# A change to a kernel

A Trainium2 kernel in raw Bass. Each change is traced through the code before it is run; then its result is given, and at the end why.

## The inputs

From the reference program:

~~~python
D_MODEL = 1024
BATCH = 1
SEQ = 512
DEPTH = 1
DEC_BATCH = 1
DEC_SEQ = 64
PAST_LEN = 512
CHUNK = 64
HEAD_DIM = 64
A_HEADS = 8
A_KV_HEADS = 2
A_GROUP = A_HEADS // A_KV_HEADS
WINDOW = 128
WIN_CHUNKS = WINDOW // CHUNK
B_HEADS = 4
D_FF = 2816
ROPE_THETA = 10000.0
RMS_EPS = 1e-6
Q_BLOCK = 128
A_Q_COLS = A_HEADS * HEAD_DIM
A_KV_COLS = A_KV_HEADS * HEAD_DIM
B_QK_COLS = 2 * B_HEADS * HEAD_DIM
B_V_COLS = B_HEADS * 2 * HEAD_DIM
IN_COLS = A_Q_COLS + 2 * A_KV_COLS + 2 * B_QK_COLS + B_V_COLS
MIX_WIDTH = A_Q_COLS + B_V_COLS
SCALE = HEAD_DIM ** -0.5
NEG = -1e30
kernel_name = "hybrid_swa_sink_diff_attn_macaron_step"
~~~

The reference program's inputs, by name, type and shape:

~~~text
x_prompt: float32 [1, 512, 1024]
x_sample: float32 [1, 64, 1024]
cache_a_k: float32 [1, 1, 128, 2, 64]
cache_a_v: float32 [1, 1, 128, 2, 64]
cache_b_k: float32 [1, 1, 512, 8, 64]
cache_b_v: float32 [1, 1, 512, 4, 128]
ffn1_norm: float32 [1, 1024]
ffn1_w_gate: float32 [1, 1024, 2816]
ffn1_w_up: float32 [1, 1024, 2816]
ffn1_w_down: float32 [1, 2816, 1024]
mix_norm: float32 [1, 1024]
w_in: float32 [1, 1024, 2304]
attn_sinks: float32 [1, 8]
lambda_q1: float32 [1, 64]
lambda_k1: float32 [1, 64]
lambda_q2: float32 [1, 64]
lambda_k2: float32 [1, 64]
subln_norm: float32 [1, 128]
w_out: float32 [1, 1024, 1024]
ffn2_norm: float32 [1, 1024]
ffn2_w_gate: float32 [1, 1024, 2816]
ffn2_w_up: float32 [1, 1024, 2816]
ffn2_w_down: float32 [1, 2816, 1024]
final_norm: float32 [1024]
~~~

## The kernel

This version passes the check below. Parts that the changes do not touch are left out, as marked.

~~~python
import concourse.bass as bass
import numpy as np
from concourse import mybir
from contextlib import ExitStack
FP32 = mybir.dt.float32
FP32R = mybir.dt.float32r
ALU = mybir.AluOpType
ACT = mybir.ActivationFunctionType
AX = mybir.AxisListType
P = 128
D_MODEL, D_FF = 1024, 2816
SEQ, DEC = 512, 64
TOK = SEQ + DEC
HALF = TOK // 2
CHUNK, HEAD = 64, 64
PAST, A_PAST = 512, 128
KD = D_MODEL // P
KF = D_FF // P
CHUNK_F = KF // 2
PLAIN = 4
KH = KD // 2
PAIRS = 4
B_HEADS = 4
SEQ_TILES = SEQ // P
TOK_TILES = SEQ_TILES + 1
V_COLS = 640
V_HALF = V_COLS // 2
V_K = KD // 2
RAW_SLOTS = 3
RAW_WIDTH = 2 * KD * P
PART = KH * P
PARTS = 7
EPS = 1e-6
NEG = -1e30
SCALE = HEAD ** -0.5
LAM_INIT = 0.2
BANK = 512
TILES = ["ka", "qa0", "qa1", "qa2", "qa3"] + [f"{n}b{h}" for h in range(B_HEADS) for n in "kq"]
FILL_START, FILL_A, FILL_B, LEAD = 3, (2, 2, 2, 2.5), (3.2, 3.2, 3.2, 3.2), 2
V_BLOCKS = 4
def make_counts():
    loads, groups, units, split_after = {}, {}, {}, []
    at = [0, 0, 0]
    def place(key, n_groups, n_units):
        loads[key], groups[key], units[key] = at
        at[0] += 1
        at[1] += n_groups
        at[2] += n_units
        split_after.append(at[1])
    for ffn in range(2):
# ... lines 51 to 67 left out
LOAD, GROUP, UNIT, SPLIT_AFTER = make_counts()
FFN1_UNITS = UNIT[("v", 0)]
SPLIT_X, SPLIT_Y, SPLIT_Z = 0, 2176, 1024
def split_base(key):
    kind = key[0]
    if kind == "qk" and key[1] == len(TILES) - 1:
        return SPLIT_Z
    return (SPLIT_X, SPLIT_Y)[key[-1] % 2]
# ... lines 76 to 78 left out
        _, ffn, f, part = key
# ... lines 80 to 83 left out
        _, ffn, c, d = key
# ... lines 85 to 93 left out
    return UNIT[("out", d - 2)] + 1 if d >= 2 else UNIT[("qk", len(TILES) - 3 + d)] + 1
GENERIC = [("v", c) for c in range(V_BLOCKS)] + [("qk", b) for b in range(len(TILES))]
GENERIC += [("out", d) for d in range(KD)] + [("gu", 1, 0, 0), ("gu", 1, 0, 1)]
def two_on(key):
    return GENERIC[GENERIC.index(key) + 2]
def block_width(key):
    if key[0] == "v":
        return V_K * V_HALF
    return CHUNK_F * P if key[0] == "dn" else KD * P
WARM_UP = 12
Y_GP = 2
def make_schedule():
    units, rounds = [], []
    for t in range(PAIRS):
        units += [("A", t, 0), ("A", t, 1), ("As", t, 0)]
    for h in range(B_HEADS):
        units += [("Bs", h, 0)] + [("B", h, i) for i in range(SEQ_TILES)] + [("L", h, 0)]
    events, done, owed, ended = [], [0], [0], [False]
    steps = (len(TILES) + 1) * KD - 1
    def step():
        heads = sum(e[0] == "L" for e in events)
        if done[0] >= min(steps, len(TILES) * KD + PAIRS + heads):
            return False
        events.append(("k", done[0] // KD, done[0] % KD))
        done[0] += 1
        return True
    def fill(n):
        owed[0] += n
        if events[-1][0] != "k" and ended[0]:
            ended[0] = False
            return
        while owed[0] >= 1 and step():
            owed[0] -= 1
            if done[0] % KD == 0:
                ended[0] = True
                break
    def score(n):
        kind, t, _ = units[n]
        last = TILES.index(f"qa{t}" if kind[0] == "A" else f"qb{t}")
        while done[0] < (last + 1) * KD + LEAD and step():
            owed[0] = max(owed[0] - 1, 0)
        events.append(("S", n))
# ... lines 136 to 146 left out
        for part in range(parts):
# ... lines 148 to 172 left out
UNITS, ROUNDS, EVENTS = make_schedule()
def leaves_after(n, part):
    kind, _, i = UNITS[n]
    return kind[1:] == "s" or (kind == "A" and i == 1 and part == 1) or (kind == "B" and i == SEQ_TILES - 1)
def hybrid_step(nc, a, o):
    stack = ExitStack()
    with stack:
        def sb(name, shape, dt=FP32, where=stack):
            return where.enter_context(nc.sbuf_tensor(name, shape, dt))
        def sem(name):
            return stack.enter_context(nc.semaphore(name))
# ... lines 184 to 187 left out
        rrow = sb("rrow", [P, TOK])
        sq = sb("sq", [P, TOK])
        ssq = sb("ssq", [P, TOK])
        ones = sb("ones", [P, P])
        eps = sb("eps", [P, 1])
        gains = sb("gains", [P, 4, KD])
        with ExitStack() as ffn_mem:
            c_hi = sb("c_hi", [P, KH, PARTS, HALF], FP32R, ffn_mem)
            c_lo = sb("c_lo", [P, KH, PARTS, HALF], FP32R, ffn_mem)
            h_hi = sb("h_hi", [P, CHUNK_F, TOK], FP32R, ffn_mem)
            h_lo = sb("h_lo", [P, CHUNK_F, TOK], FP32R, ffn_mem)
            comb = sb("comb", [P, 2 * KH, HALF], FP32, ffn_mem)
            gate = sb("gate", [P, TOK], FP32, ffn_mem)
            up = sb("up", [P, TOK], FP32, ffn_mem)
            snap_g = sb("snap_g", [P, 2, 2, HALF], FP32, ffn_mem)
            snap_u = sb("snap_u", [P, 2, HALF], FP32, ffn_mem)
        w_sum = comb[:].rearrange("p c n -> p (c n)")[:, 0:4 * PART].rearrange("p (s n) -> p s n", s=4)
        X_AT = CHUNK_F - KD
        with ExitStack() as att_mem:
            def am(name, shape, dt=FP32):
                return sb(name, shape, dt, att_mem)
            u_hi = am("u_hi", [P, KD, TOK], FP32R)
            u_lo = am("u_lo", [P, KD, TOK], FP32R)
            mix_hi = am("mix_hi", [P, KD, TOK], FP32R)
            k_all_b = am("k_all_b", [P, B_HEADS, PAST + DEC])
            k_b = am("k_b", [P, 2, SEQ])
            v_new = am("v_new", [P, TOK_TILES, V_COLS])
            v_past_b = am("v_past_b", [P, SEQ_TILES, BANK])
            probs = am("probs", [P, 2, 2 * BANK])
            trig = am("trig", [P, 2, TOK])
            q_a = am("q_a", [P, 2, SEQ])
            q_b = am("q_b", [P, 2, SEQ])
            probs_t = am("probs_t", [P, 2, BANK])
            ident = am("ident", [P, P])
            mix_lo = am("mix_lo", [P, KD, TOK], FP32R)
            o_b = am("o_b", [P, 2, TOK_TILES, P])
            sq_o = am("sq_o", [P, TOK_TILES, P])
            k_a = am("k_a", [P, SEQ])
            q_diag = am("q_diag", [P, 2, P])
            k_all_a = am("k_all_a", [P, A_PAST + DEC])
            v_past_a = am("v_past_a", [P, P])
            small = am("small", [P, 16 + 4 + 1 + 4 * HEAD])
            ident2 = am("ident2", [P, DEC])
            diag = am("diag", [P, DEC])
            st = am("st", [P, 2, 8, 4])
# ... lines 233 to 240 left out
        acc = stack.enter_context(nc.psum_tensor("acc", [P, 8, BANK], FP32))
        NORM_BANK, FINAL_BANK = 6, 0
# ... lines 243 to 251 left out
        comb_ready = sem("comb_ready")
        chi_ready = sem("chi_ready")
        c_ready = sem("c_ready")
# ... lines 255 to 259 left out
        ssq_zero = sem("ssq_zero")
        sq_ready = sem("sq_ready")
        ssq_added = sem("ssq_added")
        uhi_ready = sem("uhi_ready")
        u_ready = sem("u_ready")
# ... lines 265 to 311 left out
        def norms_u(phase):
            return KD * phase
        T_BANK, O_BANK = 6, 7
        V_BANK = [0, 1, 2, 3, 7]
        V_SUM_BANK, TOK_SUM_BANK = 4, 6
        A_BANK, B_BANK, C_BANK = (0, 4), (1, 5), (2, 6)
        PRODUCTS = ((A_BANK, 0), (C_BANK, 3), (A_BANK, 4), (B_BANK, 1), (A_BANK, 5), (C_BANK, 2), (A_BANK, 6))
        P1, P5, P6, P2, P7, P3, P4 = range(PARTS)
        def side(f):
            return (f - PLAIN if f < CHUNK_F else f - CHUNK_F) % 2
        def pairs_before(ffn, f):
            return (KF - PLAIN) * ffn + f - PLAIN
        def down_bank(d):
            return 4 + 2 * (d % 2)
        def sums_free(ffn, f):
            if f == PLAIN:
                return UNIT[("gu", ffn, PLAIN - 1, 0)] + 1, UNIT[("gu", ffn, PLAIN - 1, 1)] + 1
            if f == CHUNK_F:
                return UNIT[("dn", ffn, 0, KD - 2)] + 1, UNIT[("dn", ffn, 0, KD - 1)] + 1
            former = UNIT[("st", ffn, f - 1)]
            return former + P2 + 1, former + P3 + 1
        def first_of_chunk(f):
            return f in (PLAIN, CHUNK_F)
        def last_of_chunk(f):
            return f % CHUNK_F == CHUNK_F - 1
        def part_cols(n):
            return slice(n * PART, (n + 1) * PART)
        def tile_bank(b):
            return T_BANK if b == 1 else 0
        def tile_users(b):
            name = TILES[b]
            return [n for n, u in enumerate(UNITS) if u[0] != "L" and (
                name == "ka" and u[0][0] == "A" or name == f"qa{u[1]}" and u[0][0] == "A"
                or name[1] == "b" and int(name[2]) == u[1] and u[0][0] == "B")]
# ... lines 346 to 356 left out
        def wait_outputs_left(pe, n):
            if UNITS[n][0][0] == "A":
                pe.wait_ge(mix_ready, mix_count[n])
            else:
                pe.wait_ge(o_copied, copy_count[n])
        def mix_tile(n):
            return UNITS[n][1] + (PAIRS if UNITS[n][0] == "L" else 0)
        def pair(n):
            return 2 + 2 * (order_at[n] % 2)
        def wait_scores_banks(pe, n):
            if order_at[n] < 2:
                return
            former = bank_order[order_at[n] - 2]
            if UNITS[former][0] == "L":
                pe.wait_ge(mix_ready, mix_count[former])
            else:
                pe.wait_ge(exp_done, score_at[former] + 1)
        @block.sync
        def _(sp):
            def load_block(key, src, width):
                at = LOAD[key]
                if at >= RAW_SLOTS:
                    sp.wait_ge(split_ready, SPLIT_AFTER[at - RAW_SLOTS])
                sp.dma_start(raw[at % RAW_SLOTS][:, 0:width], src).then_inc(raw_in[at % RAW_SLOTS], 16)
            def load_gate_up(ffn, f, part):
                load_block(("gu", ffn, f, part), a[("w1gu", "w2gu")[ffn]][f, :, part, :], KD * P)
# ... lines 383 to 453 left out
        def _(pe):
            def block_ready(key):
                pe.wait_ge(split_ready, GROUP[key] + 1)
            def feature_products(bank, base, k_in_block, hi, lo, k, first, last, token_halves=(0, 1)):
                col = base + k_in_block * P
                for n, (w_part, x_part) in enumerate(((w_hi, hi), (w_hi, lo), (w_lo, hi))):
                    for t in token_halves:
                        m = nc.tensor.matmul(acc[:, bank + t, 0:HALF], w_part[:, col:col + P],
                                             x_part[:, k, t * HALF:(t + 1) * HALF],
                                             start=first and n == 0, stop=last and n == 2)
                return m
            def norm_sums(norm, bank):
                pe.wait_ge(ssq_added, KD * (norm + 1))
                for t in range(2):
                    m = nc.tensor.matmul(acc[:, bank + t, 0:HALF], ones[:], ssq[:, t * HALF:(t + 1) * HALF],
                                         start=True, stop=True)
                m.then_inc(sum_done, 1)
            def gate_up_block(ffn, f, part):
# ... lines 472 to 474 left out
                if f >= 2:
                    pe.wait_ge((g_out, u_out)[part], KF * ffn + f - 1)
                elif ffn and f == 0:
                    pe.wait_ge(res_ready, 2 * KD - 1 + part)
                elif f == 1 and part == 1:
                    pe.wait_ge(rms_done, NORMS_BEFORE[ffn] + 1)
                for k in range(KD):
                    if f == 0 and part == 0:
                        pe.wait_ge(u_ready, norms_u(2 * ffn) + k + 1)
                    if f == 0 and part == 1 and k == 2:
                        norm_sums(2 * ffn, NORM_BANK)
                    m = feature_products(bank, split_base(key), k, h_hi, h_lo, X_AT + k, k == 0, k == KD - 1)
                m.then_inc(block_used, 1)
            def wait_pair_banks(ffn, f, n):
                if n not in (P1, P5, P2):
                    return
                if f in (PLAIN, PLAIN + 1):
                    pe.wait_ge(u_out, KF * ffn + f - 1)
                elif f == CHUNK_F + 1:
# ... lines 494 to 500 left out
            def pair_products(ffn, f):
                group = GROUP[("st", ffn, f)]
                snaps = 4 * pairs_before(ffn, f)
                for n, (banks, c) in enumerate(PRODUCTS):
                    pe.wait_ge(split_ready, group + {P1: 2, P5: 1, P6: 1, P2: 2, P7: 3, P3: 3, P4: 4}[n])
                    wait_pair_banks(ffn, f, n)
                    if n in (P6, P7, P3, P4):
                        pe.wait_ge(snapped, snaps + {P6: 1, P3: 2, P7: 3, P4: 4}[n])
                    for k in range(KH):
                        if f == PLAIN:
                            pe.wait_ge(c_ready, KH * ffn + k + 1)
                        col = n * PART + k * P
                        for e, (w_part, x_part) in enumerate(((w_hi, c_hi), (w_hi, c_lo), (w_lo, c_hi))):
# ... lines 514 to 517 left out
            def wait_down_bank(ffn, c, d):
                last = CHUNK_F * (c + 1) - 1
                if d == 0:
                    pe.wait_ge(c21_out, pairs_before(ffn, last - 1) + 1)
                if d < 2:
                    pe.wait_ge(g_out, KF * ffn + last)
                elif c == 0:
                    pe.wait_ge(half_added, KD * ffn + d - 1)
                else:
                    pe.wait_ge(res_ready, DOWNS_BEFORE[ffn] + d - 1)
            def down_block(ffn, c, d):
                key = ("dn", ffn, c, d)
                block_ready(key)
                wait_down_bank(ffn, c, d)
                for k in range(CHUNK_F):
                    if d == 0:
                        pe.wait_ge(h_ready, KF * ffn + CHUNK_F * c + k + 1)
                    m = feature_products(down_bank(d), split_base(key), k, h_hi, h_lo, k, k == 0, k == CHUNK_F - 1)
                m.then_inc(block_used, 1)
            def ffn(ffn_no):
                for f in range(KF):
                    if f < PLAIN:
                        gate_up_block(ffn_no, f, 0)
                        gate_up_block(ffn_no, f, 1)
                    else:
                        pair_products(ffn_no, f)
                    if last_of_chunk(f):
                        c = f // CHUNK_F
                        for d in range(KD - (1 if ffn_no and c else 0)):
                            down_block(ffn_no, c, d)
            def last_down_block():
                key = ("dn", 1, 1, KD - 1)
                block_ready(key)
                wait_down_bank(1, 1, KD - 1)
                for t in range(2):
                    for k in range(CHUNK_F):
                        if t == 1 and k == 6:
                            final_sums(0)
                        m = feature_products(down_bank(KD - 1), split_base(key), k, h_hi, h_lo, k, k == 0,
                                             k == CHUNK_F - 1, (t,))
                    m.then_inc(last_half, 1)
                final_sums(1)
            def final_sums(t):
                bank = FINAL_BANK + t
                tok = slice(t * HALF, (t + 1) * HALF)
                if t == 0:
                    pe.wait_ge(ssq_added, KD * 4 - 1)
                nc.tensor.matmul(acc[:, bank, 0:HALF], ones[:], ssq[:, tok], start=True, stop=False)
                pe.wait_ge(last_sq, t + 1)
                nc.tensor.matmul(acc[:, bank, 0:HALF], ones[:], sq[:, tok], start=False, stop=True).then_inc(sum_done, 1)
# ... lines 568 to 694 left out
            def heads_back(n):
                h = UNITS[n][1]
                wait_scores_banks(pe, n)
                pe.wait_ge(ob_ready, h + 1)
                bank = pair(n)
                for tt in range(SEQ_TILES):
                    nc.tensor.transpose(acc[:, bank, tt * P:(tt + 1) * P], o_b[:, h % 2, tt, :], ident[:])
                nc.tensor.transpose(acc[:, bank + 1, 0:DEC], o_b[0:DEC, h % 2, SEQ_TILES, :],
                                    ident[0:DEC, 0:DEC]).then_inc(ob_turned, 1)
# ... lines 704 to 750 left out
        def _(act):
            def hi_cols(cols, src, key, n_used):
                act.wait_ge(raw_in[LOAD[key] % RAW_SLOTS], 16 * (LOAD[key] // RAW_SLOTS + 1))
                if n_used:
                    act.wait_ge(block_used, n_used)
                nc.scalar.activation(cols, src, ACT.Copy).then_inc(hi_ready, 1)
            def hi_block(key):
                base, width = split_base(key), block_width(key)
                hi_cols(w_hi[:, base:base + width], raw[LOAD[key] % RAW_SLOTS][:, 0:width], key, split_free(key))
            def hi_sums(ffn, f, half):
                act.wait_ge(sum_ready, 4 * pairs_before(ffn, f) + 3 + half)
                first = (P5, P7)[half]
                if f == CHUNK_F or f == PLAIN:
                    act.wait_ge(block_used, sums_free(ffn, f)[half])
                else:
                    act.wait_ge(block_used, UNIT[("st", ffn, f - 1)] + (P6, P3)[half] + 1)
                nc.scalar.activation(w_hi[:, first * PART:(first + 2) * PART].rearrange("p (s n) -> p s n", s=2),
                                     w_sum[:, 2 * half:2 * half + 2, :], ACT.Copy).then_inc(hi_ready, 1)
            def hi_a1(ffn, f):
                key = ("st", ffn, f)
                n_used = sums_free(ffn, f)[0]
                hi_cols(w_hi[:].rearrange("p (s n) -> p s n", s=PARTS)[:, P1:P2 + 1:P2 - P1, :],
                        raw[LOAD[key] % RAW_SLOTS][:, 0:2 * PART].rearrange("p (s n) -> p s n", s=2), key, n_used)
            def hi_a22(ffn, f):
                key = ("st", ffn, f)
                n_used = sums_free(ffn, f)[1] if first_of_chunk(f) else UNIT[("st", ffn, f - 1)] + PARTS
                hi_cols(w_hi[:, part_cols(P4)], raw[LOAD[key] % RAW_SLOTS][:, 3 * PART:4 * PART], key, n_used)
            def square(d):
                if d >= 2:
                    act.wait_ge(ssq_added, d - 1)
                nc.scalar.activation((sq, up)[d % 2][:], res[:, d, :], ACT.Square).then_inc(sq_ready, 1)
            def rms(count, bank):
                act.wait_ge(sum_done, count + 1)
                nc.scalar.activation(rrow[:, :].rearrange("p (t n) -> p t n", t=2), acc[:, bank:bank + 2, 0:HALF],
                                     ACT.Sqrt, scale=1.0 / D_MODEL, bias=eps[:, 0:1]).then_inc(rms_done, 1)
            def u_hi_part(norm, d):
                nc.scalar.activation((u_hi[:, d, :] if norm == 1 else h_hi[:, X_AT + d, :]), res[:, d, :], ACT.Copy,
                                     scale=gains[:, norm, d:d + 1]).then_inc(uhi_ready, 1)
            act.wait_ge(gains_in, 16)
            act.wait_ge(set_up, 2)
# ... lines 791 to 799 left out
                square(d)
            def silu(ffn_no, f):
                act.wait_ge(g_out, KF * ffn_no + f + 1)
                nc.scalar.activation(gate[:], gate[:], ACT.Silu).then_inc(silu_done, 1)
            def hidden_hi(ffn_no, f):
                act.wait_ge(h_full, KF * ffn_no + f + 1)
                nc.scalar.activation(h_hi[:, f % CHUNK_F, :], up[:], ACT.Copy).then_inc(hhi_ready, 1)
            def comb_hi(ffn_no, j):
                act.wait_ge(comb_ready, KH * ffn_no + j + 1)
                nc.scalar.activation(c_hi[:, j, 0, :], comb[:, 0, :], ACT.Copy)
                nc.scalar.activation(c_hi[:, j, 1:PARTS, :], comb[:, 2:PARTS + 1, :], ACT.Copy).then_inc(chi_ready, 1)
            def plain_gate_up(ffn_no, f):
                if f + 1 < PLAIN:
                    hi_block(("gu", ffn_no, f + 1, 0))
                if f == 0:
                    rms(NORMS_BEFORE[ffn_no], NORM_BANK)
                silu(ffn_no, f)
                if ffn_no and f == 0:
                    act.wait_ge(k_stored[B_HEADS - 1], 16)
                    act.wait_ge(bs_stored, 16)
                comb_hi(ffn_no, f)
                if f + 1 < PLAIN:
                    hi_block(("gu", ffn_no, f + 1, 1))
                    hidden_hi(ffn_no, f)
                else:
                    hi_sums(ffn_no, PLAIN, 0)
                    hi_a1(ffn_no, PLAIN)
            def snap(to, ffn_no, f, n):
                act.wait_ge(block_used, UNIT[("st", ffn_no, f)] + n + 1)
                nc.scalar.activation(to, acc[:, PRODUCTS[n][0][side(f)], 0:HALF], ACT.Copy).then_inc(snapped, 1)
            def take_c21(ffn_no, f):
                act.wait_ge(block_used, UNIT[("st", ffn_no, f)] + PARTS)
                act.wait_ge(h_ready, KF * ffn_no + f)
                nc.scalar.activation(up[:, 0:HALF], acc[:, A_BANK[side(f)], 0:HALF], ACT.Copy).then_inc(c21_out, 1)
            def pair_period(ffn_no, f):
                first, last = first_of_chunk(f), last_of_chunk(f)
# ... lines 836 to 857 left out
                else:
# ... lines 859 to 861 left out
                    hi_block(("dn", ffn_no, f // CHUNK_F, 1))
            def residual_next(norm, d, count):
                act.wait_ge(res_ready, count + d + 1)
                act.wait_ge(ssq_added, KD * norm + d)
                if norm < 3:
                    u_hi_part(norm, d)
                nc.scalar.activation(sq[:], res[:, d, :], ACT.Square).then_inc(sq_ready, 1)
            def ffn(ffn_no):
                for f in range(KF):
# ... lines 871 to 976 left out
            def root(n):
                h = UNITS[n][1]
                act.wait_ge(ss_ready, h + 1)
                nc.scalar.activation(ss_o[:, 1, h % 2, 0:TOK_TILES], ss_o[:, 0, h % 2, 0:TOK_TILES], ACT.Sqrt,
                                     scale=1.0 / P, bias=eps[:, 0:1]).then_inc(ss_root, 1)
            def mix_hi_b(n):
                h = UNITS[n][1]
                act.wait_ge(ob_turned, h + 1)
                act.wait_ge(coef_ready, 1)
                bank = pair(n)
                nc.scalar.activation(mix_hi[:, PAIRS + h, 0:SEQ], acc[:, bank, :], ACT.Copy, scale=lam[:, 6:7])
                nc.scalar.activation(mix_hi[:, PAIRS + h, SEQ:TOK], acc[:, bank + 1, 0:DEC], ACT.Copy,
                                     scale=lam[:, 6:7]).then_inc(mixhi_ready, 1)
# ... lines 990 to 1020 left out
        def _(dve):
            chain = [0]
            def then(ins):
                chain[0] += 1
                ins.then_inc(dv, 1)
                dve.wait_ge(dv, chain[0])
            def lo_cols(cols, src, hi, group):
                dve.wait_ge(hi_ready, group + 1)
                return nc.vector.tensor_tensor(cols, src, hi.bitcast(FP32), ALU.subtract).then_inc(split_ready, 1)
            def lo_block(key):
                base, width = split_base(key), block_width(key)
                lo_cols(w_lo[:, base:base + width], raw[LOAD[key] % RAW_SLOTS][:, 0:width],
                        w_hi[:, base:base + width], GROUP[key])
            def lo_sums(ffn, f, half):
                cols = slice((P5, P7)[half] * PART, ((P5, P7)[half] + 2) * PART)
                lo_cols(w_lo[:, cols], w_sum[:, 2 * half:2 * half + 2, :].rearrange("p s n -> p (s n)"), w_hi[:, cols],
                        GROUP[("st", ffn, f)] + 2 * half)
            def lo_a1(ffn, f):
                key = ("st", ffn, f)
                parts = slice(P1, P2 + 1, P2 - P1)
                lo_cols(w_lo[:].rearrange("p (s n) -> p s n", s=PARTS)[:, parts, :],
                        raw[LOAD[key] % RAW_SLOTS][:, 0:2 * PART].rearrange("p (s n) -> p s n", s=2),
                        w_hi[:].rearrange("p (s n) -> p s n", s=PARTS)[:, parts, :], GROUP[key] + 1)
            def lo_a22(ffn, f):
                key = ("st", ffn, f)
                lo_cols(w_lo[:, part_cols(P4)], raw[LOAD[key] % RAW_SLOTS][:, 3 * PART:4 * PART],
                        w_hi[:, part_cols(P4)], GROUP[key] + 3)
            def weight_sums(ffn, f):
                key = ("st", ffn, f)
                made = 4 * pairs_before(ffn, f)
                dve.wait_ge(raw_in[LOAD[key] % RAW_SLOTS], 16 * (LOAD[key] // RAW_SLOTS + 1))
                if f == PLAIN:
                    dve.wait_ge(c_ready, KH * (ffn + 1))
                else:
                    dve.wait_ge(split_ready, GROUP[("st", ffn, f - 1)] + 3)
                a11, a12, a21, a22 = (raw[LOAD[key] % RAW_SLOTS][:, n * PART:(n + 1) * PART] for n in range(4))
                s1, s2, s3, s4 = (w_sum[:, n, :] for n in range(4))
                nc.vector.tensor_tensor(s1, a21, a22, ALU.add).then_inc(sum_ready, 1)
                nc.vector.tensor_tensor(s3, a11, a21, ALU.subtract).then_inc(sum_ready, 1)
                dve.wait_ge(sum_ready, made + 1)
                nc.vector.tensor_tensor(s2, s1, a11, ALU.subtract).then_inc(sum_ready, 1)
                dve.wait_ge(sum_ready, made + 3)
                nc.vector.tensor_tensor(s4, a12, s2, ALU.subtract).then_inc(sum_ready, 1)
            def u_lo_part(norm, d):
                hi, lo = (u_hi[:, d, :], u_lo[:, d, :]) if norm == 1 else (h_hi[:, X_AT + d, :], h_lo[:, X_AT + d, :])
                nc.vector.scalar_tensor_tensor(out=lo, in0=res[:, d, :], scalar=gains[:, norm, d:d + 1],
                                               in1=hi.bitcast(FP32), op0=ALU.mult,
                                               op1=ALU.subtract).then_inc(u_ready, 1)
            nc.vector.memset(ones[:], 1.0).then_inc(set_up, 1)
            nc.vector.memset(eps[:], EPS).then_inc(set_up, 1)
            dve.wait_ge(gains_in, 16)
            for d in range(KD):
                dve.wait_ge(uhi_ready, d + 1)
                u_lo_part(0, d)
                if d == 0 or d == KD - 1:
                    lo_block(("gu", 0, 0, min(d, 1)))
            def halves(t):
                return t.rearrange("p (t n) -> p t n", t=2)
            def gate_out(ffn_no, f):
                dve.wait_ge(block_used, UNIT[("gu", ffn_no, f, 0)] + 1)
                bank = 4 * (f % 2)
                nc.vector.tensor_tensor(halves(gate[:, :]), acc[:, bank:bank + 2, 0:HALF], halves(rrow[:, :]),
                                        ALU.mult).then_inc(g_out, 1)
            def up_out(ffn_no, f):
                dve.wait_ge(block_used, UNIT[("gu", ffn_no, f, 1)] + 1)
                if f:
                    dve.wait_ge(h_ready, KF * ffn_no + f)
                bank = 4 * (f % 2) + 2
                nc.vector.tensor_tensor(halves(up[:, :]), acc[:, bank:bank + 2, 0:HALF], halves(rrow[:, :]),
                                        ALU.mult).then_inc(u_out, 1)
            def hidden(ffn_no, f):
                dve.wait_ge(u_out, KF * ffn_no + f + 1)
                dve.wait_ge(silu_done, KF * ffn_no + f + 1)
                if f >= PLAIN:
                    dve.wait_ge(c21_out, pairs_before(ffn_no, f) + 1)
                nc.vector.tensor_tensor(up[:], up[:], gate[:], ALU.mult).then_inc(h_full, 1)
            def hidden_lo(ffn_no, f):
                dve.wait_ge(h_full, KF * ffn_no + f + 1)
                dve.wait_ge(hhi_ready, KF * ffn_no + f + 1)
                nc.vector.tensor_tensor(h_lo[:, f % CHUNK_F, :], up[:], h_hi[:, f % CHUNK_F, :].bitcast(FP32),
                                        ALU.subtract).then_inc(h_ready, 1)
            def combine(ffn_no, j):
                if ffn_no or j:
                    dve.wait_ge(c_ready, KH * ffn_no + j)
                for e in range(2):
                    m = nc.vector.scalar_tensor_tensor(out=comb[:, 2 * e:2 * e + 2, :].rearrange("p c n -> p (c n)"),
                                                       in0=res[:, j + KH * e, :],
                                                       scalar=gains[:, 2 * ffn_no, j + KH * e:j + KH * e + 1],
                                                       in1=rrow[:], op0=ALU.mult, op1=ALU.mult)
                then(m)
                then(nc.vector.tensor_tensor(comb[:, 4:7:2, :], comb[:, 1:4:2, :], comb[:, 0:2, :], ALU.subtract))
                then(nc.vector.tensor_tensor(comb[:, 5, :], comb[:, 3, :], comb[:, 4, :], ALU.subtract))
                nc.vector.tensor_tensor(comb[:, 7, :], comb[:, 2, :], comb[:, 5, :], ALU.subtract).then_inc(comb_ready, 1)
            def combine_lo(ffn_no, j):
                dve.wait_ge(chi_ready, KH * ffn_no + j + 1)
                dve.wait_ge(comb_ready, KH * ffn_no + j + 1)
                nc.vector.tensor_tensor(c_lo[:, j, 0, :], comb[:, 0, :], c_hi[:, j, 0, :].bitcast(FP32), ALU.subtract)
                nc.vector.tensor_tensor(c_lo[:, j, 1:PARTS, :], comb[:, 2:PARTS + 1, :],
                                        c_hi[:, j, 1:PARTS, :].bitcast(FP32), ALU.subtract).then_inc(c_ready, 1)
            def plain_gate_up(ffn_no, f):
                if f + 1 < PLAIN:
                    lo_block(("gu", ffn_no, f + 1, 0))
                if f == 0:
                    dve.wait_ge(rms_done, NORMS_BEFORE[ffn_no] + 1)
                    nc.vector.reciprocal(rrow[:], rrow[:]).then_inc(r_ready, 1)
                    dve.wait_ge(r_ready, NORMS_BEFORE[ffn_no] + 1)
                gate_out(ffn_no, f)
                combine(ffn_no, f)
                if f + 1 < PLAIN:
                    up_out(ffn_no, f)
                    lo_block(("gu", ffn_no, f + 1, 1))
                    hidden(ffn_no, f)
                    combine_lo(ffn_no, f)
                    hidden_lo(ffn_no, f)
                else:
                    combine_lo(ffn_no, f)
                    weight_sums(ffn_no, PLAIN)
                    lo_sums(ffn_no, PLAIN, 0)
                    lo_a1(ffn_no, PLAIN)
            def take_c22(ffn_no, f):
                dve.wait_ge(snapped, 4 * pairs_before(ffn_no, f) + 4)
                dve.wait_ge(h_ready, KF * ffn_no + f)
                nc.vector.tensor_tensor(up[:, HALF:TOK], snap_u[:, 0, :], snap_u[:, 1, :], ALU.add).then_inc(u_out, 1)
            def take_c1(ffn_no, f):
                dve.wait_ge(block_used, UNIT[("st", ffn_no, f)] + P3 + 1)
                dve.wait_ge(h_full, KF * ffn_no + f)
                bank = B_BANK[side(f)]
                nc.vector.tensor_tensor(halves(gate[:, :]), acc[:, bank:bank + 2, 0:HALF], snap_g[:, f % 2],
                                        ALU.add).then_inc(g_out, 1)
            def pair_period(ffn_no, f):
                first, last = first_of_chunk(f), last_of_chunk(f)
# ... lines 1152 to 1172 left out
                else:
                    hidden(ffn_no, f)
                    hidden_lo(ffn_no, f)
                    lo_block(("dn", ffn_no, f // CHUNK_F, 1))
            def next_u(norm, d):
                dve.wait_ge(uhi_ready, norms_u(norm) + d + 1)
                u_lo_part(norm, d)
            def ffn(ffn_no):
# ... lines 1181 to 1237 left out
            def take_projection(b):
                dve.wait_ge(block_used, UNIT[("qk", b)] + 1)
                if b == 0:
                    dve.wait_ge(trig_ready, 2)
                else:
                    dve.wait_ge(rope_done, b)
                src = acc[:, tile_bank(b):tile_bank(b) + 2, 0:HALF]
                nc.vector.stream_shuffle(halves(turned[:, :]), src,
                                         [(i + 16) % 32 for i in range(32)]).then_inc(turn_done, 1)
                nc.vector.tensor_tensor(halves(rope_x[:, :]), src, halves(trig[:, 0, :]),
                                        ALU.mult).then_inc(x_out, 1)
# ... lines 1249 to 1330 left out
            def head_squares(n):
                t = UNITS[n][1]
                dve.wait_ge(o_squared, 2 * t + 2)
                nc.vector.tensor_reduce(ss_o[:, 0, t % 2, 0:TOK_TILES], sq_o[:], AX.X,
                                        ALU.add).then_inc(ss_ready, 1)
            def head_norm(n):
                h = UNITS[n][1]
                head_squares(n)
                dve.wait_ge(ss_root, h + 1)
                then(nc.vector.reciprocal(ss_o[:, 2, h % 2, 0:TOK_TILES], ss_o[:, 1, h % 2, 0:TOK_TILES]))
                for tt in range(TOK_TILES):
                    m = nc.vector.tensor_scalar(o_b[:, h % 2, tt, :], o_b[:, h % 2, tt, :],
                                                ss_o[:, 2, h % 2, tt:tt + 1], None, ALU.mult)
                m.then_inc(ob_ready, 1)
            def heads_back(n):
                h = UNITS[n][1]
                bank = pair(n)
                dve.wait_ge(mixhi_ready, h + 1)
                nc.vector.scalar_tensor_tensor(out=mix_lo[:, PAIRS + h, 0:SEQ], in0=acc[:, bank, :], scalar=lam[:, 6:7],
                                               in1=mix_hi[:, PAIRS + h, 0:SEQ].bitcast(FP32), op0=ALU.mult,
                                               op1=ALU.subtract)
                nc.vector.scalar_tensor_tensor(out=mix_lo[:, PAIRS + h, SEQ:TOK], in0=acc[:, bank + 1, 0:DEC],
                                               scalar=lam[:, 6:7], in1=mix_hi[:, PAIRS + h, SEQ:TOK].bitcast(FP32),
                                               op0=ALU.mult, op1=ALU.subtract).then_inc(mix_ready, 1)
            for event in EVENTS:
                if event[0] == "k" and event[2] == KD - 1 and event[1] < len(TILES):
# ... lines 1357 to 1370 left out
            for d in range(KD):
# ... lines 1372 to 1374 left out
                nc.vector.tensor_tensor(halves(res[:, d, :]), acc[:, bank:bank + 2, 0:HALF], halves(res[:, d, :]),
                                        ALU.add).then_inc(res_ready, 1)
                next_u(2, d)
            dve.wait_ge(bs_stored, 16)
# ... lines 1379 to 1381 left out
            for t in range(2):
                tok = slice(t * HALF, (t + 1) * HALF)
                dve.wait_ge(last_half, t + 1)
                nc.vector.scalar_tensor_tensor(out=res[:, KD - 1, tok], in0=acc[:, down_bank(KD - 1) + t, 0:HALF], scalar=0.5,
                                               in1=res[:, KD - 1, tok], op0=ALU.mult, op1=ALU.add).then_inc(res_ready, 1)
                dve.wait_ge(rms_done, NORMS_BEFORE[1] + 2 + t)
                nc.vector.reciprocal(rrow[:, tok], rrow[:, tok]).then_inc(final_r, 1)
# ... lines 1389 to 1394 left out
        @block.gpsimd
        def _(gp):
            steps = [0]
            def then(ins):
                steps[0] += 1
                ins.then_inc(gp_step, 1)
                gp.wait_ge(gp_step, steps[0])
            def clear_sums(norm):
                nc.gpsimd.memset(ssq[:], 0.0).then_inc(ssq_zero, 1)
                gp.wait_ge(ssq_zero, norm + 1)
            def sums(norm):
                gp.wait_ge(sum_done, SUMS_BEFORE[norm])
                clear_sums(norm)
                with gp.Fori(0, KD - 1 if norm == 3 else KD) as d:
                    gp.wait_ge(sq_ready, KD * norm + d + 1)
                    gp.wait_ge(ssq_added, KD * norm + d)
                    nc.gpsimd.tensor_tensor(ssq[:], ssq[:], sq[:], ALU.add).then_inc(ssq_added, 1)
            clear_sums(0)
            with gp.Fori(0, KD // 2) as i:
                for j in range(2):
                    gp.wait_ge(sq_ready, 2 * i + j + 1)
                    gp.wait_ge(ssq_added, 2 * i + j)
                    nc.gpsimd.tensor_tensor(ssq[:], ssq[:], (sq, up)[j][:], ALU.add).then_inc(ssq_added, 1)
            sums(1)
            gp.wait_ge(block_used, FFN1_UNITS)
            nc.gpsimd.memset(q_diag[:], 0.0).then_inc(zeroed, 1)
            gp.wait_ge(r_ready, 3)
            gp.wait_ge(consts_in, 48)
            for c in range(2):
                nc.gpsimd.tensor_tensor(trig[:, c, :], trig[:, c, :], rrow[:], ALU.mult).then_inc(trig_ready, 1)
            gp.wait_ge(trig_ready, 2)
            gp.wait_ge(zeroed, 1)
            for b, name in enumerate(TILES):
                gp.wait_ge(turn_done, b + 1)
                then(nc.gpsimd.tensor_tensor(turned[:], turned[:], trig[:, 1, :], ALU.mult))
                gp.wait_ge(x_out, b + 1)
                if name == "ka":
                    nc.gpsimd.tensor_tensor(k_a[:], rope_x[:, 0:SEQ], turned[:, 0:SEQ], ALU.add)
                    m = nc.gpsimd.tensor_tensor(k_all_a[:, A_PAST:A_PAST + DEC], rope_x[:, SEQ:TOK],
                                                turned[:, SEQ:TOK], ALU.add)
                else:
# ... lines 1436 to 1438 left out
                    if former:
                        gp.wait_ge(scores_done, max(score_at[n] for n in former) + 1)
                    if name[0] == "k":
                        if int(name[2]) >= 2:
                            gp.wait_ge(k_stored[int(name[2]) - 2], 16)
                        nc.gpsimd.tensor_tensor(k_b[:, slot, :], rope_x[:, 0:SEQ], turned[:, 0:SEQ], ALU.add)
                        m = nc.gpsimd.tensor_tensor(k_all_b[:, int(name[2]), PAST:PAST + DEC], rope_x[:, SEQ:TOK],
                                                    turned[:, SEQ:TOK], ALU.add)
                    else:
# ... lines 1448 to 1451 left out
                        if before:
                            gp.wait_ge(scores_done, max(score_at[n] for n in before) + 1)
                        for e in range(2):
                            rows = slice(HEAD * e, HEAD * e + HEAD)
# ... lines 1456 to 1459 left out
                m.then_inc(rope_done, 1)
                gp.wait_ge(rope_done, b + 1)
            sums(2)
            sums(3)
            gp.wait_ge(y_scaled, Y_GP)
            for part in range(2):
                gp.wait_ge(final_r, part + 1)
                tok = slice(part * HALF, (part + 1) * HALF)
                for d in range(Y_GP):
                    nc.gpsimd.tensor_tensor(res[:, d, tok], (gate, up)[d][:, tok], rrow[:, tok],
                                            ALU.mult).then_inc(y_gp, 1)
KV_STORES = 16 * 7
NORMS_BEFORE = (0, 3)
SUMS_BEFORE = (0, 1, 3, 4)
DOWNS_BEFORE = (0, 2 * KD)
last_round = {u: r for r, (u, _) in enumerate(ROUNDS)}
units_bs = [n for n, u in enumerate(UNITS) if u[0] == "Bs"]
HEAD_ORDER = np.concatenate([np.arange(0, 16), np.arange(32, 48), np.arange(16, 32), np.arange(48, 64)])
def kernel(**inputs):
# ... lines 1479 to 1482 left out
    def tiled(w, cols):
        k, n = w.shape
        return w.reshape(k // P, P, n // cols, cols).transpose(2, 1, 0, 3).reshape(n // cols, P, -1)
    def gate_up(g, u):
        return np.stack([tiled(g, P), tiled(u, P)], axis=2)
    def down(w):
        return tiled(w, P).reshape(KD, P, 2, -1)
    def per_partition(v):
        return v.reshape(-1, P).T
# ... lines 1492 to 1496 left out
    def head_cols(w, heads):
        return np.concatenate([w[:, h * HEAD + HEAD_ORDER] for h in heads], axis=1)
# ... lines 1499 to 1507 left out
    def keys(c, heads):
        c = c[:, :, HEAD_ORDER]
        return c.transpose(1, 2, 0).reshape(heads // 2, P, -1)
# ... lines 1511 to 1513 left out
    dims = np.tile(HEAD_ORDER, 2)
# ... lines 1515 to 1518 left out
    sink_s = np.concatenate([np.tile(sinks[0:4], (HEAD, 1)), np.tile(sinks[4:8], (HEAD, 1))], axis=0)
    lam = np.concatenate([x[n][0] for n in ("lambda_q1", "lambda_k1", "lambda_q2", "lambda_k2")])[None]
    small = np.concatenate([np.tile(sink_p, (P, 1)), sink_s, x["subln_norm"][0][:, None], np.tile(lam, (P, 1))], axis=1)
# ... lines 1522 to 1540 left out
    a = {k: nc.dram_tensor(f"in_{k}", v.shape, mybir.dt.from_np(v.dtype), kind="ExternalInput").ap()
         for k, v in arrays.items()}
    o = {k: nc.dram_tensor(f"out_{k}", s, FP32, kind="ExternalOutput").ap() for k, s in outs.items()}
# ... lines 1544 to 1547 left out
    def keys_back(k, heads):
        return k.reshape(heads, HEAD, -1)[:, back].transpose(2, 0, 1)
# ... lines 1550 to 1559 left out
~~~

## The check

Each version is built for the chip and then run in the instruction-level simulator with its race detector on. The run must end, and the outputs must be finite and agree with the reference within bounds. A version can fail by a data race, a semaphore race, a deadlock, NaN or inf, wrong values, a read of memory that it has not written, or a refusal by the build. The simulator fills memory that was never written with NaN and refuses most reads of bytes that still belong to an earlier tile.

## Change 1, to the kernel above

~~~diff
--- before.py
+++ after.py
@@ -17,7 +17,7 @@
 KD = D_MODEL // P
 KF = D_FF // P
 CHUNK_F = KF // 2
-PLAIN = 4
+PLAIN = 5
 KH = KD // 2
 PAIRS = 4
 B_HEADS = 4
@@ -30,6 +30,8 @@
 RAW_WIDTH = 2 * KD * P
 PART = KH * P
 PARTS = 7
+X_AT = PLAIN - 1
+H_SLOTS = max(CHUNK_F, X_AT + KD)
 EPS = 1e-6
 NEG = -1e30
 SCALE = HEAD ** -0.5
@@ -100,7 +102,7 @@
     if key[0] == "v":
         return V_K * V_HALF
     return CHUNK_F * P if key[0] == "dn" else KD * P
-WARM_UP = 12
+WARM_UP = 44
 Y_GP = 2
 def make_schedule():
     units, rounds = [], []
@@ -194,15 +196,15 @@
         with ExitStack() as ffn_mem:
             c_hi = sb("c_hi", [P, KH, PARTS, HALF], FP32R, ffn_mem)
             c_lo = sb("c_lo", [P, KH, PARTS, HALF], FP32R, ffn_mem)
-            h_hi = sb("h_hi", [P, CHUNK_F, TOK], FP32R, ffn_mem)
-            h_lo = sb("h_lo", [P, CHUNK_F, TOK], FP32R, ffn_mem)
-            comb = sb("comb", [P, 2 * KH, HALF], FP32, ffn_mem)
+            h_hi = sb("h_hi", [P, H_SLOTS, TOK], FP32R, ffn_mem)
+            h_lo = sb("h_lo", [P, H_SLOTS, TOK], FP32R, ffn_mem)
+            comb = sb("comb", [P, 2, 2 * KH, HALF], FP32, ffn_mem)
             gate = sb("gate", [P, TOK], FP32, ffn_mem)
             up = sb("up", [P, TOK], FP32, ffn_mem)
-            snap_g = sb("snap_g", [P, 2, 2, HALF], FP32, ffn_mem)
-            snap_u = sb("snap_u", [P, 2, HALF], FP32, ffn_mem)
-        w_sum = comb[:].rearrange("p c n -> p (c n)")[:, 0:4 * PART].rearrange("p (s n) -> p s n", s=4)
-        X_AT = CHUNK_F - KD
+        snaps = comb[:, 1]
+        snap_g = snaps[:, 0:4, :].rearrange("p (b t) n -> p b t n", b=2)
+        snap_u = snaps[:, 4:6, :]
+        w_sum = comb[:, 0].rearrange("p c n -> p (c n)")[:, 0:4 * PART].rearrange("p (s n) -> p s n", s=4)
         with ExitStack() as att_mem:
             def am(name, shape, dt=FP32):
                 return sb(name, shape, dt, att_mem)
@@ -318,7 +320,7 @@
         PRODUCTS = ((A_BANK, 0), (C_BANK, 3), (A_BANK, 4), (B_BANK, 1), (A_BANK, 5), (C_BANK, 2), (A_BANK, 6))
         P1, P5, P6, P2, P7, P3, P4 = range(PARTS)
         def side(f):
-            return (f - PLAIN if f < CHUNK_F else f - CHUNK_F) % 2
+            return (f if f < CHUNK_F else f - CHUNK_F) % 2
         def pairs_before(ffn, f):
             return (KF - PLAIN) * ffn + f - PLAIN
         def down_bank(d):
@@ -481,7 +483,7 @@
                 for k in range(KD):
                     if f == 0 and part == 0:
                         pe.wait_ge(u_ready, norms_u(2 * ffn) + k + 1)
-                    if f == 0 and part == 1 and k == 2:
+                    if f == 0 and part == 1 - ffn and k == KD - 2:
                         norm_sums(2 * ffn, NORM_BANK)
                     m = feature_products(bank, split_base(key), k, h_hi, h_lo, X_AT + k, k == 0, k == KD - 1)
                 m.then_inc(block_used, 1)
@@ -806,20 +808,25 @@
                 nc.scalar.activation(h_hi[:, f % CHUNK_F, :], up[:], ACT.Copy).then_inc(hhi_ready, 1)
             def comb_hi(ffn_no, j):
                 act.wait_ge(comb_ready, KH * ffn_no + j + 1)
-                nc.scalar.activation(c_hi[:, j, 0, :], comb[:, 0, :], ACT.Copy)
-                nc.scalar.activation(c_hi[:, j, 1:PARTS, :], comb[:, 2:PARTS + 1, :], ACT.Copy).then_inc(chi_ready, 1)
+                b = comb[:, j % 2]
+                nc.scalar.activation(c_hi[:, j, 0, :], b[:, 0, :], ACT.Copy)
+                nc.scalar.activation(c_hi[:, j, 1:PARTS, :], b[:, 2:PARTS + 1, :], ACT.Copy).then_inc(chi_ready, 1)
             def plain_gate_up(ffn_no, f):
                 if f + 1 < PLAIN:
                     hi_block(("gu", ffn_no, f + 1, 0))
                 if f == 0:
                     rms(NORMS_BEFORE[ffn_no], NORM_BANK)
+                    if ffn_no == 0:
+                        hi_block(("gu", ffn_no, 1, 1))
                 silu(ffn_no, f)
                 if ffn_no and f == 0:
                     act.wait_ge(k_stored[B_HEADS - 1], 16)
                     act.wait_ge(bs_stored, 16)
-                comb_hi(ffn_no, f)
+                if f < KH:
+                    comb_hi(ffn_no, f)
                 if f + 1 < PLAIN:
-                    hi_block(("gu", ffn_no, f + 1, 1))
+                    if ffn_no or f:
+                        hi_block(("gu", ffn_no, f + 1, 1))
                     hidden_hi(ffn_no, f)
                 else:
                     hi_sums(ffn_no, PLAIN, 0)
@@ -1074,6 +1081,13 @@
                 u_lo_part(0, d)
                 if d == 0 or d == KD - 1:
                     lo_block(("gu", 0, 0, min(d, 1)))
+                if d == KH:
+                    dve.wait_ge(sq_ready, 2)
+                    nc.vector.tensor_tensor(ssq[:], sq[:], up[:], ALU.add).then_inc(ssq_added, 2)
+            for d in range(2, KD):
+                dve.wait_ge(sq_ready, d + 1)
+                dve.wait_ge(ssq_added, d)
+                nc.vector.tensor_tensor(ssq[:], ssq[:], (sq, up)[d % 2][:], ALU.add).then_inc(ssq_added, 1)
             def halves(t):
                 return t.rearrange("p (t n) -> p t n", t=2)
             def gate_out(ffn_no, f):
@@ -1100,22 +1114,24 @@
                 nc.vector.tensor_tensor(h_lo[:, f % CHUNK_F, :], up[:], h_hi[:, f % CHUNK_F, :].bitcast(FP32),
                                         ALU.subtract).then_inc(h_ready, 1)
             def combine(ffn_no, j):
-                if ffn_no or j:
-                    dve.wait_ge(c_ready, KH * ffn_no + j)
+                b = comb[:, j % 2]
+                if j > 1 or ffn_no:
+                    dve.wait_ge(c_ready, KH * ffn_no + max(j - 1, 0))
                 for e in range(2):
-                    m = nc.vector.scalar_tensor_tensor(out=comb[:, 2 * e:2 * e + 2, :].rearrange("p c n -> p (c n)"),
+                    m = nc.vector.scalar_tensor_tensor(out=b[:, 2 * e:2 * e + 2, :].rearrange("p c n -> p (c n)"),
                                                        in0=res[:, j + KH * e, :],
                                                        scalar=gains[:, 2 * ffn_no, j + KH * e:j + KH * e + 1],
                                                        in1=rrow[:], op0=ALU.mult, op1=ALU.mult)
                 then(m)
-                then(nc.vector.tensor_tensor(comb[:, 4:7:2, :], comb[:, 1:4:2, :], comb[:, 0:2, :], ALU.subtract))
-                then(nc.vector.tensor_tensor(comb[:, 5, :], comb[:, 3, :], comb[:, 4, :], ALU.subtract))
-                nc.vector.tensor_tensor(comb[:, 7, :], comb[:, 2, :], comb[:, 5, :], ALU.subtract).then_inc(comb_ready, 1)
+                then(nc.vector.tensor_tensor(b[:, 4:7:2, :], b[:, 1:4:2, :], b[:, 0:2, :], ALU.subtract))
+                then(nc.vector.tensor_tensor(b[:, 5, :], b[:, 3, :], b[:, 4, :], ALU.subtract))
+                nc.vector.tensor_tensor(b[:, 7, :], b[:, 2, :], b[:, 5, :], ALU.subtract).then_inc(comb_ready, 1)
             def combine_lo(ffn_no, j):
+                b = comb[:, j % 2]
                 dve.wait_ge(chi_ready, KH * ffn_no + j + 1)
                 dve.wait_ge(comb_ready, KH * ffn_no + j + 1)
-                nc.vector.tensor_tensor(c_lo[:, j, 0, :], comb[:, 0, :], c_hi[:, j, 0, :].bitcast(FP32), ALU.subtract)
-                nc.vector.tensor_tensor(c_lo[:, j, 1:PARTS, :], comb[:, 2:PARTS + 1, :],
+                nc.vector.tensor_tensor(c_lo[:, j, 0, :], b[:, 0, :], c_hi[:, j, 0, :].bitcast(FP32), ALU.subtract)
+                nc.vector.tensor_tensor(c_lo[:, j, 1:PARTS, :], b[:, 2:PARTS + 1, :],
                                         c_hi[:, j, 1:PARTS, :].bitcast(FP32), ALU.subtract).then_inc(c_ready, 1)
             def plain_gate_up(ffn_no, f):
                 if f + 1 < PLAIN:
@@ -1123,17 +1139,28 @@
                 if f == 0:
                     dve.wait_ge(rms_done, NORMS_BEFORE[ffn_no] + 1)
                     nc.vector.reciprocal(rrow[:], rrow[:]).then_inc(r_ready, 1)
+                    if ffn_no == 0:
+                        lo_block(("gu", ffn_no, 1, 1))
                     dve.wait_ge(r_ready, NORMS_BEFORE[ffn_no] + 1)
-                gate_out(ffn_no, f)
-                combine(ffn_no, f)
+                else:
+                    hidden_lo(ffn_no, f - 1)
                 if f + 1 < PLAIN:
+                    gate_out(ffn_no, f)
+                    if f < KH:
+                        combine(ffn_no, f)
+                    if f:
+                        combine_lo(ffn_no, f - 1)
                     up_out(ffn_no, f)
-                    lo_block(("gu", ffn_no, f + 1, 1))
+                    if ffn_no or f:
+                        lo_block(("gu", ffn_no, f + 1, 1))
                     hidden(ffn_no, f)
-                    combine_lo(ffn_no, f)
-                    hidden_lo(ffn_no, f)
-                else:
-                    combine_lo(ffn_no, f)
+                else:
+                    if f < KH:
+                        combine(ffn_no, f)
+                    combine_lo(ffn_no, f - 1)
+                    if f < KH:
+                        combine_lo(ffn_no, f)
+                    gate_out(ffn_no, f)
                     weight_sums(ffn_no, PLAIN)
                     lo_sums(ffn_no, PLAIN, 0)
                     lo_a1(ffn_no, PLAIN)
@@ -1401,20 +1428,14 @@
                 gp.wait_ge(gp_step, steps[0])
             def clear_sums(norm):
                 nc.gpsimd.memset(ssq[:], 0.0).then_inc(ssq_zero, 1)
-                gp.wait_ge(ssq_zero, norm + 1)
+                gp.wait_ge(ssq_zero, norm)
             def sums(norm):
                 gp.wait_ge(sum_done, SUMS_BEFORE[norm])
                 clear_sums(norm)
-                with gp.Fori(0, KD - 1 if norm == 3 else KD) as d:
+                for d in range(KD - 1 if norm == 3 else KD):
                     gp.wait_ge(sq_ready, KD * norm + d + 1)
                     gp.wait_ge(ssq_added, KD * norm + d)
                     nc.gpsimd.tensor_tensor(ssq[:], ssq[:], sq[:], ALU.add).then_inc(ssq_added, 1)
-            clear_sums(0)
-            with gp.Fori(0, KD // 2) as i:
-                for j in range(2):
-                    gp.wait_ge(sq_ready, 2 * i + j + 1)
-                    gp.wait_ge(ssq_added, 2 * i + j)
-                    nc.gpsimd.tensor_tensor(ssq[:], ssq[:], (sq, up)[j][:], ALU.add).then_inc(ssq_added, 1)
             sums(1)
             gp.wait_ge(block_used, FFN1_UNITS)
             nc.gpsimd.memset(q_diag[:], 0.0).then_inc(zeroed, 1)
~~~

### Trace

1. Hunks, in order.
- `PLAIN` 4→5. `X_AT = 4` and `H_SLOTS = 12` are new.
- `WARM_UP` 12→44.
- `h_hi` and `h_lo` get 12 slots. `comb` becomes two buffers. `snap_g` and `snap_u` become views of `comb[:, 1]`, and `w_sum` of `comb[:, 0]`.
- `side(f)` becomes `f % 2` in chunk 0.
- `norm_sums` moves to k = 6, in part 1 for ffn 0 and part 0 for ffn 1.
- ACT: `comb_hi` reads `comb[:, j % 2]` and runs only for f < 4. `hi_block(("gu",0,1,1))` comes earlier.
- DVE: norm 0's `ssq` sums move here, with one increment of 2. `combine` and `combine_lo` are double-buffered, and `hidden_lo` and `combine_lo` are delayed by one f.
- Pool: the norm 0 sums go, `ssq_zero` is waited at `norm`, and `Fori` becomes `range`.

2. PSUM sides. Plain f = 3 uses banks 4 to 7 and f = 4 uses 0 to 3. Pair f = 5 has side 1, banks 4, 5, 6, and waits `u_out >= f - 1` = 4, which covers f = 0..3. Pair f = 6 has banks 0, 1, 2 and waits for 5, which covers f = 4. f = 10 has side 0, as before. These close.

3. `norm_sums` writes banks 6 and 7. Part 0 of f = 0 is in bank 0 and, by `up_out`, part 1 in bank 2. Part 1 of f = 1 needs bank 6 and waits `rms_done`. In ffn 1, part 0 waits `ssq_added >= 24`; the eighth square follows `res_ready` of out 7, whose products were already consumed. Closed.

4. Norm 0 sums. Is `ssq` read before a write? The first DVE operation writes `ssq = sq + up` after `sq_ready >= 2` and raises `ssq_added` to 2. Then d = 2 waits 3 and 2, and d = 7 waits 8 and 7, ending at 8, the value PE waits for. `square(2)` waits for 1, `square(3)` for 2, so neither `sq` nor `up` is overwritten early. Pool starts with `sums(1)` after `sum_done >= 1`; its memset makes `ssq_zero` 1, as `wait_ge(ssq_zero, 1)` needs. Closed on values.

5. Could the start deadlock? DVE reaches its first sum only after `uhi_ready >= 5`. If ACT placed `square(2)` ahead of `u_hi_part(0, 4)`, it would wait for `ssq_added >= 1` for ever. ACT's order is in omitted lines, so this remains undecided and is not charged.

6. Double-buffered `comb`. j = 0 and 1 write different buffers. j = 2 rewrites buffer 0 after `c_ready >= 1`, and `combine_lo(0)` ran at f = 1. j = 3 waits for 2, supplied at f = 2. ACT's reads of a buffer precede `chi_ready`, awaited by that `combine_lo`. At f = 4, `combine_lo(3)` gives `c_ready` 4, and `weight_sums` waits for 4 before writing `comb[:, 0]`. Snapshots into `comb[:, 1]` follow pair products, which wait for `c_ready` through k = 3. Closed.

7. Plain pipeline. At f = 1 DVE's `hidden_lo(0)` needs `hhi_ready` 1, which ACT raises at the end of its f = 0. `up_out(1)` then finds `h_ready >= 1`. For ffn 0, hi and lo of (1,1) come after (1,0) on both engines, so group order holds. At f = 4, `gate_out(4)` precedes `weight_sums`, while ACT does `silu(4)` then `hi_sums`: no cycle. Hidden slots 0..3 are disjoint from input slots 4..11; slot 4 follows `up_out(4)`. Closed.

8. The FFN and attention memories are successive `ExitStack`s, so their tensors reuse the same bytes. The resizing needs an address check, relative to the first of them.
- FFN: `c_hi` and `c_lo` are 4·7·288·4 = 32256 each, to 64512. A slot is 576·4 = 2304.
- Old `h_hi`, 25344, ends at 89856; old `h_lo` ends at 115200.
- New `h_hi`, 27648, ends at 92160; new `h_lo` ends at 119808.
- Attention: `u_hi` 18432, `u_lo` 36864, `mix_hi` 55296, `k_all_b` 64512, `k_b` 68608, `v_new` 81408, `v_past_b` 89600, `probs` 97792, `trig` 102400, `q_a` 106496, `q_b` 110592, `probs_t` 114688, `ident` 115200 (end offsets). `mix_lo` is 115200 to 133632.
In the passing code, `h_lo` ended exactly where `mix_lo` begins. Now they overlap by 4608 bytes.

9. Which slots overlap? `h_lo[:, X_AT + 6]` is slot 10: 92160 + 23040 = 115200 to 117504, the bytes of `mix_lo[:, 0, :]`. Slot 11 is 117504 to 119808, the bytes of `mix_lo[:, 1, :]`.

10. Are both live together? In the output projection DVE adds bank results into `res[:, d, :]`, increments `res_ready`, then runs `next_u(2, d)`. That waits only for `uhi_ready >= 16 + d + 1`; `u_lo_part(2, d)` then writes `h_lo[:, X_AT + d, :]`. For d = 6 the printed dependencies are out 6's result, the residual and ACT's scaled copy. PE meanwhile takes output block 7, whose low product reads the `mix_lo` bytes, k = 0 among them. Could something hold DVE until block 7 finishes? `uhi_ready` for d = 6 comes from `residual_next`, which waits for `res_ready` count 7 and for `ssq_added` 22, neither tied to block 7. The omitted `out_step` text may hold other waits, but the visible DVE order puts next_u(2, 6) before iteration 7, where block 7's result is taken. Nothing printed orders PE's read before DVE's write.

11. The d = 7 write follows block 7's result, so slot 11 is safe. `h_hi` input slots cover 73728 to 92160, below both mix tensors. `comb` at 119808 is rewritten only after the norm that includes res 7. `mix_hi` at 36864 to 55296 lies in the c region, guarded by that same norm. The overlap at slot 10 alone is open. The Trainium skill describes engines as independent streams ordered only by semaphores; unsynchronised access to one memory is a hazard.

12. Other items: Pool's unrolled range keeps its waits. The new DVE add takes fp32 SBUF operands at partition 0, which is legal. FFN memory now ends at 142848, below the attention total, so space does not grow.

13. Ranking: the strongest finding is DVE's write of `h_lo` slot 10 over `mix_lo[:, 0, :]` while PE's output block 7 may still read it. The race needs no particular timing to be unordered. A startup deadlock through the unseen ACT order is possible but unsupported. The forecast is a data race at the end of the output projection.

Verdict before the run: it fails with a data race (chance of passing: 17 in 100).

### Result

The version failed with a data race.

~~~text
RaceCondition: Single-core race (core 0)
WRITE(h_lo) without proper synchronization with prior op READ(mix_lo) which is PE instruction #4572, but this WRITE is only synchronized with PE instructions through #4569.
Prior Instruction I-5532 :  PE Matmult out=[dt.float32@acc_set+1024:[[4096, 128], [1, 288]]] in=[dt.float32r@mix_lo_set:[[4608, 128], [1, 288]], dt.float32r@w_hi_set+2176:[[3584, 128], [1, 128]]] start_tensor_calc=False stop_tensor_calc=False tile_size=(128, 128) tile_position=(0, 0) 
Current Instruction I-12096 : DVE TensorScalarPtr wait:S[uhi_ready]>=23 out=[dt.float32r@h_lo_set+5760:[[6912, 128], [1, 576]]] in=[dt.float32@res_set+3456:[[4608, 128], [1, 576]], dt.float32@gains_set+22:[[32, 128], [1, 1]], dt.float32@h_hi_set+5760:[[6912, 128], [1, 576]]] op0=AluOpType.mult reverse0=False op1=AluOpType.subtract reverse1=False apply_transpose=False is_tensor_scalar_addr=False is_scalar_tensor_tensor=True is_tensor_tensor_scan=False negate_second_output=False  update:S[u_ready]++1
~~~

## Trying a fix

Steps 8 to 10 found it: `h_lo_set+5760` is slot 10, `uhi_ready` 23 and `gains_set+22` mean d = 6, and `w_hi_set+2176` with `mix_lo_set` is out 7 at k = 0. Allocating the 5120-byte `o_b` before `mix_lo` clears both overlapped slots.

~~~diff
--- before.py
+++ after.py
@@ -222,6 +222,6 @@
             probs_t = am("probs_t", [P, 2, BANK])
             ident = am("ident", [P, P])
+            o_b = am("o_b", [P, 2, TOK_TILES, P])
             mix_lo = am("mix_lo", [P, KD, TOK], FP32R)
-            o_b = am("o_b", [P, 2, TOK_TILES, P])
             sq_o = am("sq_o", [P, TOK_TILES, P])
             k_a = am("k_a", [P, SEQ])
~~~

`mix_lo` moves to 120320 to 138752, above the end of `h_lo` at 119808; `o_b` is dead before the output projection, and the total is unchanged. `comb` and `gate` overlap `mix_lo` but are written only after out 7. The remaining risk is the longer FFN region: `up` now ends at 142848, over part of `k_a`, and a store of `k_a` in left-out lines may lack a wait before the second FFN. That is likely covered. Chance of passing: 80 in 100.

The patched version passed the check.

The run confirms that swapping the two allocations removes the race and brings no new one; it was not run on a chip. The patch cures the fault, adds no wait and gives up nothing of the change; no other place needs mending.

"written only after out 7" is too wide: `comb` and `gate` are also written in the first FFN, before `mix_lo` holds data. "`o_b` is dead before the output projection" is too wide as well: `make_schedule` allows steps of output block 0 before the last `L` unit, while `o_b` is still in use. The swap needs less: PE's last transposes from `o_b` come before output block 6 ends, and DVE writes slot 10 only after it has taken that block's result.

"likely covered" guessed at left-out lines about the store of `k_a`; the check reported no race there.

## Why change 1 failed

The deciding rule, from the code and the message, is that when tensors share bytes and different engines access them, semaphores must order the last use of the shared bytes through the one before the first write of those bytes through the other, directly or through a chain of waits. Here the last use is a read.

Before the change no such order was needed at these lines: `h_lo` ended exactly where `mix_lo` began.

A chip has the same unordered write and read: the Trainium skill's architecture page says engines run in parallel and unsynchronised access to the same memory is a hazard. Not run there.

The trace in hindsight. Steps 8 to 10 decided it; the offsets, slot 10, the 4608-byte overlap and the PE/DVE pair agree with the message.

Step 11 is false in "below both mix tensors": the `h_hi` input slots, 73728 to 92160, lie above `mix_hi` (36864 to 55296) and below `mix_lo`. They are still disjoint from both.

Step 10 is false in "`res_ready` count 7": the wait is `count + d + 1`, which with 8 earlier increments from the first FFN is 15, the seventh output result.

Step 5 rested on left-out ACT order. The failing run reached the output projection, and the patched version keeps the same start and passed, so that doubt is settled: no deadlock. Step 10 also left `out_step` unseen; the message confirms no wait there orders the pair.

To carry over. When a change enlarges or reindexes tensors in one of two memory scopes that reuse the same bytes, recompute end offsets of both scopes and check that at each new overlap the last use of the old tensor is ordered before the first write of the new one. Between engines that takes a semaphore wait or a chain of them.
